# Two-layer diffusion transformer with three attention groups, modulation and feed-forward

A Trainium2 kernel in Tile, and a series of changes to it. Each change is traced through the code, then its result is given.

The kernel runs two transformer layers over 512 sequence and 256 context tokens, with features on the partitions, and keeps operands as high and low halves in one large tile `R` so that `gemm_step` can form each product from three matmuls. Weights are loaded through `raw` tiles and, except those of the modulation, split by `split_one` into a two-slot ring or a fixed place named in `DEST`, and looked up through `chunk`. `attn` is a software pipeline over units: one turn exponentiates `u`, normalises `u1`, transposes `u2` into `PT` and, after the last block of a head in one of the two streams, multiplies by V in `av(u3)`; projection and output matmuls are emitted between its yields. `wo_first`, `wo_second`, `ln`, `pair` and `ffn_out` then do the output projection, the normalisation and the feed-forward part. The framework orders overlapping accesses to a tile in the order in which the code emits them, and rotating tags with few slots bound how far work runs ahead.

## The inputs

The reference program's inputs, by name, type and shape:

~~~text
x: float32 [1, 512, 1024]
c: float32 [1, 1024]
ctx: float32 [1, 256, 1024]
c_ctx: float32 [1024]
w_ada: float32 [2, 1024, 6144]
b_ada: float32 [2, 6144]
w_in: float32 [2, 1024, 2560]
w_o: float32 [2, 1024, 1024]
sink: float32 [2, 6]
lam_q1: float32 [2, 32]
lam_k1: float32 [2, 32]
lam_q2: float32 [2, 32]
lam_k2: float32 [2, 32]
subln_g: float32 [2, 64]
na_bias: float32 [2, 6, 15, 31]
ln1_g: float32 [2, 1024]
ln1_b: float32 [2, 1024]
w_ffn_in: float32 [2, 1024, 5632]
w_ffn_out: float32 [2, 2816, 1024]
ln2_g: float32 [2, 1024]
ln2_b: float32 [2, 1024]
~~~

## The kernel

This version passes the check below. Parts that the changes do not touch are left out, as marked.

~~~python
import math
from contextlib import ExitStack
import numpy as np
import concourse.bass as bass
import concourse.tile as tile
from concourse import mybir
from concourse._compat import with_exitstack
F32 = mybir.dt.float32
F32R = mybir.dt.float32r
BF16 = mybir.dt.bfloat16
AF = mybir.ActivationFunctionType
ALU = mybir.AluOpType
AX = mybir.AxisListType
P = 128
D = 1024
KD = 8
SEQ = 512
CTX = 256
NT = SEQ + CTX
DEPTH = 2
DFF = 2816
KF = 22
NEG = -1e30
EPS = 1e-5
ALPHA = (2.0 * DEPTH) ** 0.25
QS = {"a": 0.125, "b": 32.0 ** -0.5, "c": 0.125}
PROJ = [("ak", 0), ("aq", 0), ("av", 0), ("aq", 1), ("aq", 2)]
# ... lines 28 to 31 left out
PROJ_COL = {"aq": 0, "ak": 384, "av": 512, "bq": 640, "bk": 896, "bv": 1152, "cq": 1408, "ck": 1792, "cv": 2176}
NPROJ = len(PROJ)
H0 = 0
G0 = 12288
VR, VSL = G0, 1536
QR, QSL = VR + 3 * VSL, 1536
KR, KSL = QR + 2 * QSL, 1536
# ... lines 39 to 41 left out
RTOT = W0 + 2 * WSL
SM = {}
_c = 0
for _n, _w in (("cT", 16), ("b_ada", 96), ("sink", 12), ("subg", 2), ("ln", 64), ("lam", 256)):
    SM[_n] = (_c, _w)
    _c += _w
NSM = _c
def ffn_out_blocks(l):
    if l == 0:
        return [(f, k) for half in range(2) for f in range(KD) for k in range(11 * half, 11 * half + 11)]
    return [(f, k) for f in range(KD) for k in range(KF)]
@with_exitstack
def hybrid_dit_kernel(ctx: ExitStack, tc, xc, small, cbc, w_ada, w_in, w_o, w_fi, w_fo, cbias, rope, consts, out):
    nc = tc.nc
    cp = ctx.enter_context(tc.tile_pool(name="cp", bufs=1))
    pp = ctx.enter_context(tc.tile_pool(name="pp", bufs=3))
    tp = ctx.enter_context(tc.tile_pool(name="tp", bufs=4))
    rp = ctx.enter_context(tc.tile_pool(name="rp", bufs=3))
    st = ctx.enter_context(tc.tile_pool(name="st", bufs=16))
    dp = ctx.enter_context(tc.tile_pool(name="dp", bufs=1, space=bass.MemoryType.DRAM))
    ps = ctx.enter_context(tc.tile_pool(name="ps", bufs=1, space=bass.MemoryType.PSUM))
    R = cp.tile([P, RTOT], F32R, name="R")
    OZ = cp.tile([P, KD, NT], F32, name="OZ")
    RB = cp.tile([P, 2048], F32, name="RB")
    MK = cp.tile([P, 640], F32, name="MK")
    ident = cp.tile([P, P], F32, name="ident")
    bones = cp.tile([P, P], F32, name="bones")
    ones32 = cp.tile([P, 32], F32, name="ones32")
    mean_w = cp.tile([P, P], F32, name="mean_w")
    sm = cp.tile([P, NSM - 256], F32, name="sm")
    cs32 = cp.tile([P, KD, 32], F32, name="cs32")
    mod = [cp.tile([P, 2, 48], F32, name=f"mod{l}") for l in range(DEPTH)]
    ab = cp.tile([P, DEPTH, 2, 2, 2, KD], F32, name="ab")
    gp = cp.tile([P, DEPTH, 2, 2, KD], F32, name="gp")
    lam = cp.tile([P, DEPTH], F32, name="lam")
    nsink = cp.tile([P, 12], F32, name="nsink")
    gs = cp.tile([P, DEPTH], F32, name="gs")
    epsb = cp.tile([P, 1], F32, name="epsb")
    def G():
        return ps.tile([P, 512], F32, tag="g", name="g", bufs=2)
    def X():
        return ps.tile([P, 512], F32, tag="x", name="x", bufs=2)
    def SB():
        return ps.tile([P, 1024], F32, tag="s", name="s", bufs=2)
    x2d = dp.tile([KD, P, SEQ], F32, name="x2d")
    def T():
        return tp.tile([P, 512], F32, tag="t", name="t")
    def PT_(n=NT):
        return pp.tile([P, NT], F32, tag="P", name="P")[:, 0:n]
    def S1(n=1):
        return st.tile([P, 4], F32, tag="s", name="s")[:, 0:n]
    def smc(name, off=0, n=None):
        c, w = SM[name]
        return sm[:, c + off:c + off + (w - off if n is None else n)]
    def rows(base, stride):
        def f(k, part, c0, n):
            o = base + (2 * k + part) * stride + c0
            return R[:, o:o + n]
        return f
    h_nt = rows(H0, NT)
    h_sq = rows(H0, SEQ)
    g_l = [rows(G0, NT), rows(8192, SEQ)]
    o_l = [h_nt, h_sq]
    ADA_PROJ = {}
# ... lines 106 to 139 left out
    DEST = {("o", 0, 2): G0, ("o", 0, 3): EV0, ("o", 0, 4): QR, ("o", 0, 5): QR + 2048, ("o", 0, 6): QR + 4096,
# ... lines 141 to 148 left out
    RAW = 3
# ... lines 150 to 153 left out
    def load_to(i):
        while state["dma"] < min(i, len(chunks)):
            j = state["dma"]
            kind, l, n = chunks[j]
            t = rp.tile([P, 1024], F32, tag="raw", name="raw")
            nc.sync.dma_start(out=t, in_=src[kind][l, n])
            raw[j] = t
            state["dma"] += 1
    def split_one(key):
        j = pos[key]
        kind, l, n = key
        load_to(j + 1)
        t = raw.pop(j)
        if key in DEST:
            o = DEST[key]
        else:
            o = W0 + (state["slot"] % 2) * WSL
            state["slot"] += 1
            owner[o] = key
        hi, lo = R[:, o:o + 1024], R[:, o + 1024:o + 2048]
        sc = 0.125 if kind == "in" and PROJ[n][0] in ("aq", "cq") else 1.0
        nc.scalar.activation(out=hi, in_=t, func=AF.Copy, scale=sc)
        nc.vector.scalar_tensor_tensor(out=lo, in0=t, scalar=sc, in1=hi.bitcast(F32), op0=ALU.mult, op1=ALU.subtract)
        split[key] = (o, hi, lo)
    def chunk(key, pre=True):
        j = pos[key]
        if j > state["last"]:
            state["last"] = j
        if key not in split:
            split_one(key)
        o, hi, lo = split[key]
        assert key in DEST or owner[o] == key, key
        if state["w"] != key:
            state["w"] = key
            if pre and key in wnext:
                presplit(wnext[key])
            load_to(state["last"] + 1 + RAW)
        return hi, lo
    def presplit(key):
        if key not in split and pos[key] < state["dma"] + 1 and pos[key] - state["last"] <= RAW:
            split_one(key)
    def raw_chunk(key):
        j = pos[key]
        assert j > state["last"], (key, chunks[state["last"]])
        state["last"] = j
        load_to(j + 1)
        t = raw.pop(j)
        load_to(j + RAW)
        return t
    def mm(outp, lhsT, rhs, start, stop):
        nc.tensor.matmul(out=outp, lhsT=lhsT, rhs=rhs, start=start, stop=stop)
    def gemm_step(wh, wl, kk, src_, k, c0, nn, outp, first, last):
        a, b = wh[:, kk * P:(kk + 1) * P], wl[:, kk * P:(kk + 1) * P]
        mh, ml = src_(k, 0, c0, nn), src_(k, 1, c0, nn)
        mm(outp, a, mh, first, False)
        mm(outp, a, ml, False, False)
        mm(outp, b, mh, False, last)
        return 3 * 0.2165 * nn / 512
    deferred = []
    def flush_deferred():
        while deferred:
            deferred.pop(0)()
    def weave(main, side, lead=0.0):
        tm, ts = 0.0, -lead
        side = iter(side)
        alive = True
        for q in main:
            tm += q
            while alive and ts <= tm:
                try:
                    ts += next(side)
                except StopIteration:
                    alive = False
        for _ in side:
            pass
    def drain(g):
        for _ in g:
            pass
    def ada_pe(c):
# ... lines 233 to 240 left out
        def fin():
            nc.tensor.transpose(out=b[:, 0:P], in_=a, identity=ident)
            r = S1(2)
            nc.vector.tensor_reduce(out=r, in_=b[:, 0:P].rearrange("p (g m) -> p m g", g=4)[:, 0:2, :], axis=AX.X, op=ALU.add)
            nc.vector.tensor_scalar(out=mod[0][:, :, c], in0=r, scalar1=smc("b_ada", c, 1),
                                    scalar2=1.0 if c // 8 in (1, 4) else 0.0, op0=ALU.add, op1=ALU.add)
        return fin
    def ada_dve(c):
        t = raw_chunk(("ada", 1, c))
        for s in range(2 if c < 16 else 1):
            nc.vector.tensor_tensor_reduce(out=T().bitcast(BF16), in0=t, in1=RB[:, 1024 * s:1024 * s + 1024], scale=1.0,
                                           scalar=smc("b_ada", 48 + c, 1), op0=ALU.mult, op1=ALU.add,
                                           accum_out=mod[1][:, s, c:c + 1])
        if c in (15, 39):
            v = mod[1][:, :, c - 7:c + 1] if c == 15 else mod[1][:, 0, c - 7:c + 1]
            nc.vector.tensor_scalar(out=v, in0=v, scalar1=1.0, scalar2=None, op0=ALU.add)
    def rsqrt(o, v, t):
        nc.scalar.activation(out=o, in_=v, func=AF.Sqrt)
        nc.vector.reciprocal(out=o, in_=o)
        nc.vector.scalar_tensor_tensor(out=t, in0=v, scalar=-0.5, in1=o, op0=ALU.mult, op1=ALU.mult)
        nc.vector.tensor_tensor(out=t, in0=t, in1=o, op=ALU.mult)
        nc.vector.scalar_tensor_tensor(out=o, in0=t, scalar=1.5, in1=o, op0=ALU.add, op1=ALU.mult)
    def modc(l, s, which, f):
        c = 8 * which + f
        return mod[l][:, s, c:c + 1]
    def lnp(l, which):
        return smc("ln", l * 32 + which * 8, 8)
    def make_ab(l, ln, s, ml, scx, shx):
        g, b = lnp(l, 2 * ln), lnp(l, 2 * ln + 1)
        sc = mod[ml][:, s, 8 * scx:8 * scx + 8]
        sh = mod[ml][:, s, 8 * shx:8 * shx + 8]
        nc.vector.tensor_tensor(out=ab[:, l, ln, s, 0, :], in0=g, in1=sc, op=ALU.mult)
        t = st.tile([P, 8], F32, tag="s8", name="s8", bufs=2)
        nc.vector.tensor_tensor(out=t, in0=b, in1=sc, op=ALU.mult)
        nc.vector.tensor_tensor(out=ab[:, l, ln, s, 1, :], in0=t, in1=sh, op=ALU.add)
    def make_gate(l, w):
        ns = 2 if l == 0 else 1
        c = 16 if w == 0 else 40
        nc.vector.tensor_scalar(out=gp[:, l, w, 0:ns, :], in0=mod[l][:, 0:ns, c:c + 8], scalar1=1.0 / ALPHA, scalar2=None, op0=ALU.mult)
    class Sums:
        t = None
        def get(self):
            if self.t is None:
                self.t = SB()
            return self.t
    def resid(l, w, f, s, c0, n, acc, sb):
        z = OZ[:, f, c0:c0 + n]
        nc.vector.scalar_tensor_tensor(out=z, in0=acc, scalar=gp[:, l, w, s, f:f + 1], in1=z, op0=ALU.mult, op1=ALU.add)
        q = T()[:, 0:n]
        nc.scalar.activation(out=q, in_=z, func=AF.Square)
        def sums():
            j = f % 4
            for o, v in ((0, z), (512, q)):
                nc.tensor.matmul(out=sb.get()[32 * j:32 * j + 32, o:o + n], lhsT=ones32, rhs=v,
                                 start=(f < 4), stop=(f >= 4), tile_position=(0, 32 * j))
        deferred.append(sums)
    def ln(l, w, s, c0, n, sb, last=False):
        hd = h_sq if (l == 1 and w == 0) else h_nt
        su, sq = sb.get()[:, 0:n], sb.get()[:, 512:512 + n]
        t1, t2 = T()[:, 0:n], T()[:, 0:n]
        nc.scalar.copy(out=t1, in_=su)
        nc.scalar.copy(out=t2, in_=sq)
        yield 1.2 * n / 512
        mm(su, mean_w, t1, True, True)
        mm(sq, mean_w, t2, True, True)
        m2 = T()[:, 0:n]
        nc.scalar.activation(out=m2, in_=su, func=AF.Square)
        nc.vector.tensor_tensor(out=m2, in0=sq, in1=m2, op=ALU.subtract)
        nc.vector.tensor_scalar(out=m2, in0=m2, scalar1=0.0, scalar2=EPS / ALPHA ** 2, op0=ALU.max, op1=ALU.add)
        rs, mr = PT_(n), PT_(n)
        rsqrt(rs, m2, mr)
        nc.vector.tensor_tensor(out=mr, in0=su, in1=rs, op=ALU.mult)
        yield 3.5 * n / 512
        for f in range(KD):
            z = OZ[:, f, c0:c0 + n]
            nc.vector.tensor_tensor(out=z, in0=z, in1=rs, op=ALU.mult)
            nc.vector.tensor_tensor(out=z, in0=z, in1=mr, op=ALU.subtract)
            if last:
                o = T()[:, 0:n]
                nc.scalar.activation(out=o, in_=z, func=AF.Identity, scale=lnp(l, 2)[:, f:f + 1], bias=lnp(l, 3)[:, f:f + 1])
                nc.sync.dma_start(out=out[f, :, c0:c0 + n], in_=o)
                yield 1.4 * n / 512
                continue
            A, B = ab[:, l, w, s, 0, f:f + 1], ab[:, l, w, s, 1, f:f + 1]
            hi, lo = hd(f, 0, c0, n), hd(f, 1, c0, n)
            t = T()[:, 0:n]
            nc.vector.tensor_scalar(out=t, in0=z, scalar1=A, scalar2=B, op0=ALU.mult, op1=ALU.add)
            nc.scalar.copy(out=hi, in_=t)
            nc.vector.tensor_tensor(out=lo, in0=t, in1=hi.bitcast(F32), op=ALU.subtract)
            if w == 0 or s == 0:
                nc.gpsimd.tensor_scalar(out=z, in0=z, scalar1=lnp(l, 2 * w)[:, f:f + 1], scalar2=lnp(l, 2 * w + 1)[:, f:f + 1],
                                        op0=ALU.mult, op1=ALU.add)
                if w == 1:
                    nc.sync.dma_start(out=x2d[f], in_=z)
            yield 2.3 * n / 512
    scr = {}
    done = set()
    def perm_q(a):
        return a.rearrange("p (r j c) -> p j r c", r=8, j=4)
    def out_q(a):
        return a.rearrange("p (j r c) -> p j r c", j=4, r=8)
    def c_order(o, i):
        i4 = i.rearrange("p (r c) -> p r c", c=64)[:, :, 8:56].rearrange("p r (t c) -> p t r c", c=16)
        ie = i.rearrange("p (r e c) -> p r e c", r=8, c=8)[:, :, 0:8:7, :]
        return ((o[:, 0:384].rearrange("p (t r c) -> p t r c", r=8, c=16), i4),
                (o[:, 384:512].rearrange("p (r e c) -> p r e c", r=8, c=8), ie))
    ev_i = [0]
    def ev_slot():
        o = EV0 + (ev_i[0] % 2) * EVSL
        ev_i[0] += 1
        return o
# ... lines 352 to 354 left out
    def proj(l, n, only=None, pre=True):
        kind, i = PROJ[n]
        grp, typ = kind
        key = (l, kind, i)
        wh, wl = chunk(("in", l, n), pre)
        streams = [(0, 0, SEQ)]
        if l == 0 or typ != "q":
# ... lines 362 to 373 left out
        elif key not in scr:
            scr[key] = dp.tile([P, 2, NT], F32R, name=f"scr_{l}_{kind}_{i}")
        final = streams[-1][0] == 1 or (l == 1 and typ == "q")
        for s, c0, nn in streams:
# ... lines 378 to 382 left out
            if typ == "v":
# ... lines 384 to 389 left out
                def vfin(t=t, s=s, nn=nn, vs=vs, key=key):
# ... lines 391 to 395 left out
                    V = R[:, vs:vs + VSL].rearrange("p (k h t d) -> p k h t d", k=6, h=2, t=2)
# ... lines 397 to 439 left out
    def heads(l):
        out_ = []
        for h in range(6):
            out_.append(("a", h))
        for h in range(4):
            out_.append(("b", h))
        for h in range(6):
            out_.append(("c", h))
        return out_
    def needs(l, grp, h):
        if grp == "a":
            return [(l, "ak", 0), (l, "aq", h // 2)]
        return [(l, grp + "k", h // 2), (l, grp + "q", h // 2)]
    def load_head(l, grp, h):
# ... lines 454 to 459 left out
        if grp == "b":
# ... lines 461 to 464 left out
            Q = R[:, qsl:qsl + 2 * NT].rearrange("p (m n) -> p m n", m=2)
            K = R[:, ksl:ksl + 2 * NT].rearrange("p (m n) -> p m n", m=2)
# ... lines 467 to 476 left out
        if grp == "c" or h % 3 == 0:
            ksl = KR + (k_i[0] % 2) * KSL
            k_i[0] += 1
            K = R[:, ksl:ksl + 2 * NT].rearrange("p (m n) -> p m n", m=2)
# ... lines 481 to 489 left out
    def load_bias(l, h):
        o = (cb_i[0] % 2) * 768
        cb_i[0] += 1
        cbs[(l, h)] = o
        nc.sync.dma_start(out=RB[:, o:o + 768], in_=cbias[l, h])
    class Unit:
        pass
    def attn(l):
# ... lines 498 to 510 left out
        def load_upto(i, force):
            while loaded[0] <= min(i, len(hl) - 1):
                g, h = hl[loaded[0]]
                ok = all(x in done for x in needs(l, g, h))
                if not ok:
                    return False
                load_head(l, g, h)
                loaded[0] += 1
            return True
        def scores(u):
            PF = u.S = SB()
# ... lines 522 to 538 left out
            K = [R[:, ksl + e * NT:ksl + (e + 1) * NT] for e in range(2)]
# ... lines 540 to 545 left out
            if g == "a":
                w = list(range(max(b - 1, 0), min(b + 1, 3) + 1))
                W = P * len(w)
# ... lines 549 to 596 left out
        def expo(u):
            if u.grp == "b":
                nc.scalar.activation(out=u.P[:, 0:u.n], in_=u.S[:, u.sp:u.sp + u.n], func=AF.Exp, bias=u.nm, accum_out=u.sum)
            else:
                pv = u.P[:, 0:u.ne]
                nc.scalar.activation(out=pv, in_=pv, func=AF.Exp, scale=-1.0, bias=u.nm, accum_out=u.sum)
        def norm(u, prev):
            r = S1()
            nc.vector.reciprocal(out=r, in_=u.sum)
            pv = u.P[:, 0:u.n]
            if u.grp != "b":
                nc.vector.tensor_scalar(out=pv, in0=pv, scalar1=r, scalar2=None, op0=ALU.mult)
                return
            if u.m == 0:
                u.r = r
                return
            c1 = S1()
            nc.vector.tensor_tensor(out=c1, in0=r, in1=lam[:, l:l + 1], op=ALU.mult)
            nc.vector.tensor_scalar(out=pv, in0=pv, scalar1=c1, scalar2=None, op0=ALU.mult)
            nc.vector.scalar_tensor_tensor(out=pv, in0=prev.P[:, 0:u.n], scalar=prev.r, in1=pv, op0=ALU.mult, op1=ALU.subtract)
        PT = R[:, PT0:PT0 + 6144].rearrange("p (t k q) -> p t k q", t=2, k=6)
        def transp(u):
            k = u.kts
            if len(k) == 4 and k[1] - k[0] == 1:
                grps = [(0, 4, None)]
            elif len(k) == 2:
                grps = [(0, 2, 1)]
            elif len(k) == 6:
                grps = [(0, 3, 1), (3, 3, 1)]
            else:
                nw = len(k) - 2
                grps = [(0, nw, k[1] - k[0]), (nw, 2, 1)]
            qc = slice(u.b * P, (u.b + 1) * P)
            los = []
            bk = None
            for i0, n, sd in grps:
                if bk is None or len(k) > 4:
                    bk, off = X(), 0
                iv = bk[:, off:off + n * P]
                for i in range(n):
                    nc.tensor.transpose(out=iv[:, i * P:(i + 1) * P], in_=u.P[:, (i0 + i) * P:(i0 + i + 1) * P], identity=ident)
                off += n * P
                ovs = []
                for t in range(2):
                    if sd is None:
                        base = PT[:, t, k[i0]:k[i0] + 1, qc]
                        ov = bass.AP(tensor=base.tensor, offset=base.offset,
                                     ap=[list(base.ap[0]), [(k[2] - k[0]) * 512, 2], [512, 2], [1, P]])
                    else:
                        ov = PT[:, t, k[i0]:k[i0] + sd * (n - 1) + 1:sd, qc]
                    ovs.append(ov)
                if sd is None:
                    iv = iv.rearrange("p (a k q) -> p a k q", a=2, k=2)
                else:
                    iv = iv.rearrange("p (k q) -> p k q", q=P)
                nc.scalar.copy(out=ovs[0], in_=iv)
                los.append((ovs[1], iv, ovs[0]))
            return los
        def transp_lo(los):
            for o, iv, h in los:
                nc.vector.tensor_tensor(out=o, in0=iv, in1=h.bitcast(F32), op=ALU.subtract)
        def av(u):
            g, h = u.grp, u.h
            if g == "a":
                vs, hh = vslot[(l, "av", 0)], h // 3
                ot = h // 2
            elif g == "b":
                vs, hh = vslot[(l, "bv", h // 2)], h % 2
                ot = 3 + h // 2
            else:
                vs, hh = vslot[(l, "cv", h // 2)], h % 2
                ot = 5 + h // 2
            vuse[vs] -= 1
            V = R[:, vs:vs + VSL].rearrange("p (k h d) -> p k h d", k=6, h=2)
            ab_ = X()
            pieces = []
            if u.s == 1:
                nq = 256
                for i in range(2):
                    pieces.append((4 + i, PT[:, :, i, 0:256], ab_[:, 0:256]))
            else:
                nq = 512
                for kt in (4,):
                    pieces.append((kt, PT[:, :, kt, :], ab_[:, :]))
                for kt in range(4):
                    if g == "a":
                        q0, q1 = max(kt - 1, 0) * P, (min(kt + 1, 3) + 1) * P
                        pieces.append((kt, PT[:, :, kt, q0:q1], ab_[:, q0:q1]))
                    elif g == "b":
                        pieces.append((kt, PT[:, :, kt, :], ab_[:, :]))
                    elif kt < 3:
                        pieces.append((kt, PT[:, :, kt, kt * P:(kt + 2) * P], ab_[:, kt * P:(kt + 2) * P]))
                    else:
                        pieces.append((kt, PT[:, :, kt, :].rearrange("p t (b q) -> p t b q", q=P)[:, :, 0:4:3, :],
                                       ab_[:, :].rearrange("p (b q) -> p b q", q=P)[:, 0:4:3, :]))
            if u.s == 0:
                pieces.append((5, PT[:, :, 5, :], ab_[:, :]))
            for i, (kt, pv, ov) in enumerate(pieces):
                for t in range(2):
                    mm(ov, V[:, kt, hh, :], pv[:, t], i == 0 and t == 0, i == len(pieces) - 1 and t == 1)
            a = 64 * (h % 2)
            t = T()
            nc.scalar.copy(out=t[0:64, 0:nq], in_=ab_[64:128, 0:nq])
            o = OZ[a:a + 64, ot, (0 if u.s == 0 else SEQ):(SEQ if u.s == 0 else NT)]
            i0, i1 = ab_[0:64, 0:nq], t[0:64, 0:nq]
            if g == "c" and u.s == 0:
                o, i0, i1 = perm_q(o), out_q(i0), out_q(i1)
            nc.vector.tensor_tensor(out=o, in0=i0, in1=i1, op=ALU.add)
            ocount[(l, ot)] = ocount.get((l, ot), 0) + 1
            if ocount[(l, ot)] == (4 if l == 0 else 2):
                if ot in (3, 4):
                    b_norm(ot)
                else:
                    odone[(l, ot)] = True
        def b_norm(k):
            cs = [(0, SEQ)] + ([(SEQ, CTX)] if l == 0 else [])
            for c0, n in cs:
                def step(c0=c0, n=n):
                    q = T()[:, 0:n]
                    bb = X()[:, 0:n]
                    z = OZ[:, k, c0:c0 + n]
                    nc.scalar.activation(out=q, in_=z, func=AF.Square)
                    nc.tensor.matmul(out=bb, lhsT=bones, rhs=q, start=True, stop=True)
                    nc.scalar.activation(out=q, in_=bb, func=AF.Identity, scale=1.0 / 64, bias=epsb)
                    rs, t = T()[:, 0:n], T()[:, 0:n]
                    rsqrt(rs, q, t)
                    nc.vector.tensor_tensor(out=z, in0=z, in1=rs, op=ALU.mult)
                    if c0 == cs[-1][0]:
                        odone[(l, k)] = True
                later.append(step)
        N = len(units)
        later = []
        def get(i):
            return units[i] if 0 <= i < N else None
        def prep(u):
            hi_ = hidx[(u.grp, u.h)]
            if u.first:
                while not load_upto(hi_, True):
                    yield "need"
            else:
                load_upto(hi_ + 1, False)
            scores(u)
        yield from prep(units[0])
        for ti in range(N + 3):
            u, u1, u2, u3, nx = get(ti), get(ti - 1), get(ti - 2), get(ti - 3), get(ti + 1)
            if u is not None:
                rowmax(u)
                expo(u)
            yield "fill"
            if nx is not None:
                yield from prep(nx)
            else:
                att["s_done"] = u is None
            if u3 is not None and u3.lastb:
                g, h = u3.grp, u3.h
                vk = (l, g + "v", 0 if g == "a" else h // 2)
                while vk not in done:
                    yield "need"
                av(u3)
            los = []
            if u2 is not None and not (u2.grp == "b" and u2.m == 0):
                los = transp(u2)
            transp_lo(los)
            if u1 is not None:
                norm(u1, u2)
            if later and ti % 4 == 0:
                later.pop(0)()
            yield "fill"
    def n_fills(l):
        return 2 * ((6 if l == 0 else 4) * (6 + 8 + 6) + 3)
    def conv_o(l, k):
        for c0, n in ((0, SEQ),) + (((SEQ, CTX),) if l == 0 else ()):
            z = OZ[:, k, c0:c0 + n]
            hi, lo = o_l[l](k, 0, c0, n), o_l[l](k, 1, c0, n)
            b = k in (3, 4)
            sc = gs[:, l:l + 1] if b else 1.0
            nc.scalar.activation(out=hi, in_=z, func=AF.Identity if b else AF.Copy, scale=sc)
            nc.vector.scalar_tensor_tensor(out=lo, in0=z, scalar=sc, in1=hi.bitcast(F32), op0=ALU.mult, op1=ALU.subtract)
        if l == 0:
            nc.sync.dma_start(out=OZ[:, k, :], in_=xc[k])
        else:
            nc.sync.dma_start(out=OZ[:, k, 0:SEQ], in_=x2d[k])
    def wo_first(l, s, c0, nn, sb):
        make_gate(l, 0)
        conv = 0
        act = []
        nf = 0
        while nf < KD or act:
            while conv < KD and odone.get((l, conv)):
                conv_o(l, conv)
                conv += 1
            while len(act) < 2 and nf < KD:
                wh, wl = chunk(("o", l, nf), nf < KD - 1)
                act.append([nf, 0, G()[:, 0:nn], wh, wl])
                nf += 1
            a = next((q for q in act if q[1] < conv), None)
            if a is None:
                yield None
                continue
            f, k, acc, wh, wl = a
            yield gemm_step(wh, wl, k, o_l[l], k, c0, nn, acc, k == 0, k == KD - 1)
            if k == 3:
                flush_deferred()
            a[1] += 1
            if a[1] == KD:
                act.remove(a)
                resid(l, 0, f, s, c0, nn, acc, sb)
        flush_deferred()
    def wo_second(l, s, c0, nn, sb):
        for f in range(KD):
            wh, wl = chunk(("o", l, f), False)
            acc = G()[:, 0:nn]
            for k in range(KD):
                yield gemm_step(wh, wl, k, o_l[l], k, c0, nn, acc, k == 0, k == KD - 1)
                if k == 3:
                    flush_deferred()
            resid(l, 0, f, s, c0, nn, acc, sb)
            if f < 2:
                split_one(("fi", l, f))
        flush_deferred()
    def pair(l, pr, q, streams, ada=None, pre=(True, True)):
        hs = h_nt if l == 0 else h_sq
        g = g_l[l]
        ts = {}
        for gu in range(2):
            key = ("fi", l, 2 * pr + gu)
            wh, wl = chunk(key, pre[gu])
            both = SB() if len(streams) == 2 else G()
            for i, (s, c0, nn) in enumerate(streams):
                acc = both[:, 512 * i:512 * i + nn]
                for k in range(KD):
                    yield gemm_step(wh, wl, k, hs, k, c0, nn, acc, k == 0, k == KD - 1)
                    if k == 3:
                        flush_deferred()
                if gu == 0:
                    t = T()[:, 0:nn]
                    ts[c0] = t
                    nc.scalar.activation(out=t, in_=acc, func=AF.Silu)
                else:
                    t = ts[c0]
                    nc.vector.tensor_tensor(out=t, in0=t, in1=acc, op=ALU.mult)
                    hi, lo = g(q, 0, c0, nn), g(q, 1, c0, nn)
                    nc.scalar.copy(out=hi, in_=t)
                    nc.vector.tensor_tensor(out=lo, in0=t, in1=hi.bitcast(F32), op=ALU.subtract)
            if ada is not None:
                ada()
    def ffn_out(l, kind, base, fs, k0, per, streams, res, ada=None):
        g = g_l[l]
        prev = None
        for f in fs:
            both = SB() if len(streams) == 2 else G()
            bs = [(c0, nn, both[:, 512 * i:512 * i + nn]) for i, (c0, nn) in enumerate(streams)]
            for k in range(per):
                ci, bo = divmod(base + f * per + k, 8)
                if kind is None:
                    wh, wl = chunk(("fo", l, ci), False)
                else:
                    wh, wl = chunk((kind, l, ci), (kind, ci) != ("fo2", 21))
                if ada is not None and ci != prev:
                    prev = ci
                    ada()
                for c0, nn, b in bs:
                    yield gemm_step(wh, wl, bo, g, k0 + k, c0, nn, b, k == 0, k == per - 1)
                if k == 4:
                    flush_deferred()
            for s, c0, nn, sb in res:
                acc = next(b[:, c0 - m0:c0 - m0 + nn] for m0, mn, b in bs if m0 <= c0 < m0 + mn)
                if sb is not None:
                    resid(l, 1, f, s, c0, nn, acc, sb)
                else:
                    z = OZ[:, f, c0:c0 + nn]
                    nc.vector.scalar_tensor_tensor(out=z, in0=acc, scalar=gp[:, l, 1, s, f:f + 1], in1=z,
                                                   op0=ALU.mult, op1=ALU.add)
        if res[0][3] is not None:
            flush_deferred()
    att = {"s_done": False}
    odone = {}
    ocount = {}
    def run_attention(l, gemm, total, lead):
        st_ = {"credit": 0.0, "used": 0.0, "alive": True}
        gi = iter(gemm)
        def pump():
            n = 0
            while st_["alive"] and st_["credit"] > 0.0:
                try:
                    q = next(gi)
                except StopIteration:
                    st_["alive"] = False
                    flush_deferred()
                    break
                if q is None:
                    flush_deferred()
                    st_["credit"] = 0.0
# ... lines 890 to 897 left out
        for ev in attn(l):
            if ev == "need":
                before = len(done)
                st_["credit"] = max(st_["credit"], 0.0) + 0.3
                if not pump() and len(done) == before:
                    raise RuntimeError("attention waits for a projection that never comes")
            else:
# ... lines 905 to 912 left out
    with ExitStack():
# ... lines 914 to 927 left out
        for l in range(DEPTH):
# ... lines 929 to 940 left out
            nc.vector.tensor_scalar(out=lam[:, l:l + 1], in0=lam[:, l:l + 1], scalar1=lam_init, scalar2=None, op0=ALU.add)
            nc.vector.tensor_scalar(out=gs[:, l:l + 1], in0=smc("subg", l, 1), scalar1=1.0 - lam_init, scalar2=None, op0=ALU.mult)
        L0 = [(0, 0, SEQ), (1, SEQ, CTX)]
        for k in range(KD):
            f1 = ada_pe(k)
            f2 = ada_pe(8 + k)
            x = PT_()
            nc.sync.dma_start(out=x, in_=xc[k])
            f1()
            f2()
            for s, c0, nn in L0:
                A, B = modc(0, s, 1, k), modc(0, s, 0, k)
                hi, lo = h_nt(k, 0, c0, nn), h_nt(k, 1, c0, nn)
                t = T()[:, 0:nn]
                nc.vector.tensor_scalar(out=t, in0=x[:, c0:c0 + nn], scalar1=A, scalar2=B, op0=ALU.mult, op1=ALU.add)
                nc.scalar.copy(out=hi, in_=t)
                nc.vector.tensor_tensor(out=lo, in0=t, in1=hi.bitcast(F32), op=ALU.subtract)
        nc.sync.dma_start(out=RB.rearrange("p (a n) -> p a n", a=4), in_=rope)
        nc.sync.dma_start(out=MK, in_=consts[:, P:P + 640])
        sa, sb_ = Sums(), Sums()
        def main0():
            for n in range(NPROJ):
                yield from proj(0, n)
                for c in ADA_PROJ[n]:
                    deferred.append(ada_pe(c))
                    yield 0.75
            flush_deferred()
            yield from wo_first(0, 0, 0, SEQ, sa)
        total = NPROJ * 36 * 0.2165 + 32 * 0.75 + 8.0
        run_attention(0, main0(), total, 20.0)
        nc.sync.dma_start(out=RB, in_=cbc)
        nc.scalar.activation(out=RB, in_=RB, func=AF.Silu)
        for s in range(2):
            make_ab(0, 0, s, 0, 4, 3)
        make_gate(0, 1)
        weave(wo_second(0, 1, SEQ, CTX, sb_), ln(0, 0, 0, 0, SEQ, sa))
        def lag_pairs(l, a, b, sums):
            def first():
                for pr in range(3):
                    yield from pair(l, pr, pr, [a], pre=(True, pr < 2))
            weave(first(), ln(l, 0, b[0], b[1], b[2], sums))
            for pr in range(3):
                drain(pair(l, pr, pr, [b], pre=(False, False)))
        ada_n = [0]
        def ada_next():
            if ada_n[0] < 48:
                ada_dve(ada_n[0])
                ada_n[0] += 1
        lag_pairs(0, L0[0], L0[1], sb_)
        for pr in range(3, 11):
            drain(pair(0, pr, pr, L0, ada_next))
        drain(ffn_out(0, "fo", 0, range(KD), 0, 11, [(0, SEQ), (SEQ, CTX)], [(s, c0, nn, None) for s, c0, nn in L0], ada_next))
        for pr in range(11, 22):
            drain(pair(0, pr, pr - 11, L0, ada_next))
        for s in range(2):
            make_ab(0, 1, s, 1, 1, 0)
        sa, sb_ = Sums(), Sums()
        drain(ffn_out(0, "fo", 88, range(KD), 0, 11, [(0, SEQ)], [(0, 0, SEQ, sa)]))
        weave(ffn_out(0, "fo2", 88, range(KD), 0, 11, [(SEQ, CTX)], [(1, SEQ, CTX, sb_)]), ln(0, 1, 0, 0, SEQ, sa))
        att["s_done"] = False
        nc.sync.dma_start(out=RB.rearrange("p (a n) -> p a n", a=4), in_=rope)
        def first1():
            for n in range(4):
                yield from proj(1, n, (0,))
        weave(first1(), ln(0, 1, 1, SEQ, CTX, sb_))
        sa, sb_ = Sums(), Sums()
        def main1():
            yield from proj(1, 0, (1,), False)
            yield from proj(1, 2, (1,), False)
            for n in range(4, NPROJ):
                yield from proj(1, n)
            flush_deferred()
            yield from wo_first(1, 0, 0, 256, sa)
        total = 16 * 24 * 0.2165 + 12 * 12 * 0.2165 + 8.0
        run_attention(1, main1(), total, 8.0)
        make_ab(1, 0, 0, 1, 4, 3)
        make_gate(1, 1)
        weave(wo_second(1, 0, 256, 256, sb_), ln(1, 0, 0, 0, 256, sa))
        lag_pairs(1, (0, 0, 256), (0, 256, 256), sb_)
        for pr in range(3, 22):
            drain(pair(1, pr, pr, [(0, 0, SEQ)]))
        sa, sb_ = Sums(), Sums()
        drain(ffn_out(1, "fo", 0, range(6), 0, KF, [(0, SEQ)], [(0, 0, 256, sa), (0, 256, 256, sb_)]))
        drain(ffn_out(1, "fo", 0, range(6, 8), 0, KF, [(0, 256)], [(0, 0, 256, sa)]))
        weave(ffn_out(1, None, 0, range(6, 8), 0, KF, [(256, 256)], [(0, 256, 256, sb_)]), ln(1, 1, 0, 0, 256, sa, True))
        drain(ln(1, 1, 0, 256, 256, sb_, True))
def _consts():
    f = np.float32
# ... lines 1029 to 1034 left out
    consts = np.concatenate([ident, mk], axis=1)
    rope = np.zeros((P, 4, SEQ), f)
    tpos = np.arange(SEQ)
    pos = np.stack([tpos // 64, tpos % 64]).astype(f)
    for g, hd in ((0, 64), (1, 32)):
# ... lines 1040 to 1049 left out
def _bias_index():
# ... lines 1051 to 1053 left out
    for t in range(3):
        a, b = np.meshgrid(r8, np.arange(16), indexing="ij")
        tiles.append((a.reshape(-1), (8 + 16 * t + b).reshape(-1)))
    a, e, b = np.meshgrid(r8, np.arange(2), np.arange(8), indexing="ij")
    tiles.append((a.reshape(-1), (56 * e + b).reshape(-1)))
    idx_r = np.zeros((3, P, 256), np.int64)
    idx_c = np.zeros((3, P, 256), np.int64)
# ... lines 1061 to 1071 left out
def _blocks(w, order):
    K, F = w.shape
    b = w.reshape(K // P, P, F // P, P).transpose(2, 0, 1, 3)
    fs = np.array([o[0] for o in order])
    ks = np.array([o[1] for o in order])
    b = b[fs, ks]
    return np.ascontiguousarray(b.reshape(len(order) // 8, 8, P, P).transpose(0, 2, 1, 3)).reshape(len(order) // 8, P, 1024)
def kernel(**inputs):
# ... lines 1080 to 1096 left out
    def put(name, v):
        c, w = SM[name]
        small[:, c:c + w] = v.reshape(v.shape[0], w) if v.shape[0] == P else np.broadcast_to(v.reshape(1, w), (P, w))
# ... lines 1100 to 1112 left out
    for name, v in ins:
        v = np.ascontiguousarray(v)
        arrays[f"in_{name}_dram"] = v
        args.append(nc.dram_tensor(f"in_{name}_dram", v.shape, mybir.dt.from_np(v.dtype), kind="ExternalInput").ap())
    args.append(nc.dram_tensor("out_0_dram", (KD, P, SEQ), F32, kind="ExternalOutput").ap())
# ... lines 1118 to 1123 left out
~~~

## The check

Each version is built for the chip and then run in the instruction-level simulator with its race detector on. The run must end, and the outputs must be finite and agree with the reference within bounds. A version can fail by a data race (a PSUM bank conflict among them), a semaphore race, a deadlock, NaN or inf, wrong values, a read of memory that it has not written, or a refusal by the build. The simulator fills memory that was never written with NaN and refuses most reads of bytes that still belong to an earlier tile. Tile gives a tile its slot at its first write; tiles of one tag take their slots in the order in which the code first writes them, while other ready work may be reordered; a deadlock over slots is found when the kernel is built.

## Change 1, to the kernel above

~~~diff
--- before.py
+++ after.py
@@ -804,7 +804,7 @@
         flush_deferred()
     def wo_second(l, s, c0, nn, sb):
         for f in range(KD):
-            wh, wl = chunk(("o", l, f), False)
+            wh, wl = split[("o", l, f)][1:]
             acc = G()[:, 0:nn]
             for k in range(KD):
                 yield gemm_step(wh, wl, k, o_l[l], k, c0, nn, acc, k == 0, k == KD - 1)
~~~

The change makes `wo_second` take its weight halves from `split[("o", l, f)]` directly instead of calling `chunk(("o", l, f), False)`. Two things are to be checked: whether every `("o", l, f)` entry in `split` still names intact data in `R` when `wo_second` reads it, and whether raw loads and `state` are where later `split_one` and `chunk` calls need them without the skipped `load_to`.

`wo_first` calls `chunk(("o", l, nf), nf < KD - 1)` for `nf` 0 to 7, and `chunk` runs `split_one` for any key not in `split`, so all eight entries exist before `wo_second`. The old call there found its key in `split`, had `pre` False and returned `hi, lo`; `split[("o", l, f)][1:]` is that same pair. The refills `split_one(("fi", l, f))` still follow `resid` for `f` 0 and 1. Each view is read between the same writes as in the kernel, where the assert `key in DEST or owner[o] == key` holds.

The skipped call ended in `load_to(state["last"] + 1 + RAW)`. The call for `("o", l, 7)` in `wo_first` made that request already, and `split_one` does not change `state["last"]`. The loop `while state["dma"] < min(i, len(chunks))` had nothing left to start. `state["w"]` is `("o", l, 7)` after `wo_second` either way, so `pair` enters `chunk` from the same state and the emitted instructions are the same.

Verdict: it passes the check.

Result: the version passed the check.

## Change 2, to the kernel above

This one passes the check and is taken as given; a later change starts from it.

~~~diff
--- before.py
+++ after.py
@@ -811,8 +811,6 @@
                 if k == 3:
                     flush_deferred()
             resid(l, 0, f, s, c0, nn, acc, sb)
-            if f < 2:
-                split_one(("fi", l, f))
         flush_deferred()
     def pair(l, pr, q, streams, ada=None, pre=(True, True)):
         hs = h_nt if l == 0 else h_sq
@@ -849,9 +847,9 @@
             for k in range(per):
                 ci, bo = divmod(base + f * per + k, 8)
                 if kind is None:
-                    wh, wl = chunk(("fo", l, ci), False)
+                    _, wh, wl = split[("fo", l, ci)]
                 else:
-                    wh, wl = chunk((kind, l, ci), (kind, ci) != ("fo2", 21))
+                    wh, wl = chunk((kind, l, ci))
                 if ada is not None and ci != prev:
                     prev = ci
                     ada()
~~~

## Change 3, on top of change 2

~~~diff
--- before.py
+++ after.py
@@ -50,6 +50,7 @@
     if l == 0:
         return [(f, k) for half in range(2) for f in range(KD) for k in range(11 * half, 11 * half + 11)]
     return [(f, k) for f in range(KD) for k in range(KF)]
+DBG = None
 @with_exitstack
 def hybrid_dit_kernel(ctx: ExitStack, tc, xc, small, cbc, w_ada, w_in, w_o, w_fi, w_fo, cbias, rope, consts, out):
     nc = tc.nc
@@ -254,12 +255,6 @@
         if c in (15, 39):
             v = mod[1][:, :, c - 7:c + 1] if c == 15 else mod[1][:, 0, c - 7:c + 1]
             nc.vector.tensor_scalar(out=v, in0=v, scalar1=1.0, scalar2=None, op0=ALU.add)
-    def rsqrt(o, v, t):
-        nc.scalar.activation(out=o, in_=v, func=AF.Sqrt)
-        nc.vector.reciprocal(out=o, in_=o)
-        nc.vector.scalar_tensor_tensor(out=t, in0=v, scalar=-0.5, in1=o, op0=ALU.mult, op1=ALU.mult)
-        nc.vector.tensor_tensor(out=t, in0=t, in1=o, op=ALU.mult)
-        nc.vector.scalar_tensor_tensor(out=o, in0=t, scalar=1.5, in1=o, op0=ALU.add, op1=ALU.mult)
     def modc(l, s, which, f):
         c = 8 * which + f
         return mod[l][:, s, c:c + 1]
@@ -307,8 +302,9 @@
         nc.scalar.activation(out=m2, in_=su, func=AF.Square)
         nc.vector.tensor_tensor(out=m2, in0=sq, in1=m2, op=ALU.subtract)
         nc.vector.tensor_scalar(out=m2, in0=m2, scalar1=0.0, scalar2=EPS / ALPHA ** 2, op0=ALU.max, op1=ALU.add)
+        nc.scalar.activation(out=m2, in_=m2, func=AF.Sqrt)
         rs, mr = PT_(n), PT_(n)
-        rsqrt(rs, m2, mr)
+        nc.vector.reciprocal(out=rs, in_=m2)
         nc.vector.tensor_tensor(out=mr, in0=su, in1=rs, op=ALU.mult)
         yield 3.5 * n / 512
         for f in range(KD):
@@ -704,28 +700,23 @@
             nc.vector.tensor_tensor(out=o, in0=i0, in1=i1, op=ALU.add)
             ocount[(l, ot)] = ocount.get((l, ot), 0) + 1
             if ocount[(l, ot)] == (4 if l == 0 else 2):
-                if ot in (3, 4):
-                    b_norm(ot)
-                else:
+                if ot == 4:
+                    b_norm()
+                    odone[(l, 3)] = odone[(l, 4)] = True
+                elif ot != 3:
                     odone[(l, ot)] = True
-        def b_norm(k):
-            cs = [(0, SEQ)] + ([(SEQ, CTX)] if l == 0 else [])
-            for c0, n in cs:
-                def step(c0=c0, n=n):
+        def b_norm():
+            for k in (3, 4):
+                for c0, n in ((0, SEQ),) + (((SEQ, CTX),) if l == 0 else ()):
                     q = T()[:, 0:n]
                     bb = X()[:, 0:n]
                     z = OZ[:, k, c0:c0 + n]
                     nc.scalar.activation(out=q, in_=z, func=AF.Square)
                     nc.tensor.matmul(out=bb, lhsT=bones, rhs=q, start=True, stop=True)
-                    nc.scalar.activation(out=q, in_=bb, func=AF.Identity, scale=1.0 / 64, bias=epsb)
-                    rs, t = T()[:, 0:n], T()[:, 0:n]
-                    rsqrt(rs, q, t)
-                    nc.vector.tensor_tensor(out=z, in0=z, in1=rs, op=ALU.mult)
-                    if c0 == cs[-1][0]:
-                        odone[(l, k)] = True
-                later.append(step)
+                    nc.scalar.activation(out=q, in_=bb, func=AF.Sqrt, scale=1.0 / 64, bias=epsb)
+                    nc.vector.reciprocal(out=q, in_=q)
+                    nc.vector.tensor_tensor(out=z, in0=z, in1=q, op=ALU.mult)
         N = len(units)
-        later = []
         def get(i):
             return units[i] if 0 <= i < N else None
         def prep(u):
@@ -747,24 +738,30 @@
                 yield from prep(nx)
             else:
                 att["s_done"] = u is None
+            los = []
+            if u2 is not None and not (u2.grp == "b" and u2.m == 0):
+                los = transp(u2)
+            transp_lo(los)
+            if u1 is not None:
+                norm(u1, u2)
             if u3 is not None and u3.lastb:
                 g, h = u3.grp, u3.h
                 vk = (l, g + "v", 0 if g == "a" else h // 2)
                 while vk not in done:
                     yield "need"
                 av(u3)
-            los = []
-            if u2 is not None and not (u2.grp == "b" and u2.m == 0):
-                los = transp(u2)
-            transp_lo(los)
-            if u1 is not None:
-                norm(u1, u2)
-            if later and ti % 4 == 0:
-                later.pop(0)()
             yield "fill"
     def n_fills(l):
         return 2 * ((6 if l == 0 else 4) * (6 + 8 + 6) + 3)
     def conv_o(l, k):
+        if DBG:
+            n = NT if l == 0 else SEQ
+            if k not in (3, 4):
+                nc.sync.dma_start(out=DBG[f"d_o{l}"][k], in_=OZ[:, k, 0:n])
+            else:
+                t = PT_(n)
+                nc.vector.tensor_scalar(out=t, in0=OZ[:, k, 0:n], scalar1=gs[:, l:l + 1], scalar2=None, op0=ALU.mult)
+                nc.sync.dma_start(out=DBG[f"d_o{l}"][k], in_=t)
         for c0, n in ((0, SEQ),) + (((SEQ, CTX),) if l == 0 else ()):
             z = OZ[:, k, c0:c0 + n]
             hi, lo = o_l[l](k, 0, c0, n), o_l[l](k, 1, c0, n)
@@ -786,7 +783,7 @@
                 conv_o(l, conv)
                 conv += 1
             while len(act) < 2 and nf < KD:
-                wh, wl = chunk(("o", l, nf), nf < KD - 1)
+                wh, wl = chunk(("o", l, nf))
                 act.append([nf, 0, G()[:, 0:nn], wh, wl])
                 nf += 1
             a = next((q for q in act if q[1] < conv), None)
@@ -804,7 +801,7 @@
         flush_deferred()
     def wo_second(l, s, c0, nn, sb):
         for f in range(KD):
-            wh, wl = chunk(("o", l, f), False)
+            wh, wl = split[("o", l, f)][1:]
             acc = G()[:, 0:nn]
             for k in range(KD):
                 yield gemm_step(wh, wl, k, o_l[l], k, c0, nn, acc, k == 0, k == KD - 1)
@@ -984,7 +981,12 @@
             if ada_n[0] < 48:
                 ada_dve(ada_n[0])
                 ada_n[0] += 1
+        if DBG:
+            nc.sync.dma_start(out=DBG["d_mod"][0], in_=mod[0])
         lag_pairs(0, L0[0], L0[1], sb_)
+        if DBG:
+            for f in range(KD):
+                nc.sync.dma_start(out=DBG["d_x1_0"][f], in_=OZ[:, f, :])
         for pr in range(3, 11):
             drain(pair(0, pr, pr, L0, ada_next))
         drain(ffn_out(0, "fo", 0, range(KD), 0, 11, [(0, SEQ), (SEQ, CTX)], [(s, c0, nn, None) for s, c0, nn in L0], ada_next))
@@ -1014,6 +1016,9 @@
         make_ab(1, 0, 0, 1, 4, 3)
         make_gate(1, 1)
         weave(wo_second(1, 0, 256, 256, sb_), ln(1, 0, 0, 0, 256, sa))
+        if DBG:
+            nc.sync.dma_start(out=DBG["d_mod"][1], in_=mod[1])
+            nc.sync.dma_start(out=DBG["d_x2"], in_=x2d)
         lag_pairs(1, (0, 0, 256), (0, 256, 256), sb_)
         for pr in range(3, 22):
             drain(pair(1, pr, pr, [(0, 0, SEQ)]))
~~~

The change computes inverse roots by `Sqrt` and `reciprocal`, runs `b_norm` at once for both tiles, moves `av(u3)` after `transp(u2)`, relaxes presplitting in `wo_first`, and adds `DBG` dumps. Two things are to be checked: whether `PT` still holds the head of `u3` when `av` reads it, and whether the presplit after `("o", l, 7)` writes only parts of `R` that are free.

`PT` is one view of `R`, 2 × 6 × 512, shared by all heads. `transp(u)` writes columns `slice(u.b * P, (u.b + 1) * P)` of the unit's key tiles, and `av(u3)` reads all blocks after the `lastb` unit. In group `a`, the unit after it is a block 0: a sequence block 0 has window tiles 0 and 1, and a context block is read back from tiles 0 and 1 too. `transp(u2)` therefore writes columns 0 to 127 of these tiles, now before `av(u3)` reads tile 0 over columns 0 to 255. The read is ordered after the write, so the first 128 queries use another unit's weights.

At the second place `pre` is true for `("o", l, 7)`, so `presplit` may split the next key while `wo_second` still has to read all `o` halves. The ring has two slots, and reading `split` directly bypasses the assert `owner[o] == key`. Any fault from this comes later: the `chunk` call with `nf` at 7 comes only after six products finish, each needing `conv` at 8, so every head has already passed `av`.

Verdict: it gives wrong values.

Result: the version gave wrong values.

~~~text
output 0 (1, 512, 1024): relative error 5.611e-01 (under 2e-2 is asked for); farthest at (0, 376, 67): -15.342238426208496 for 1.5178401470184326
~~~

## Change 4, to the kernel above

This one passes the check and is taken as given; some later changes start from it.

~~~diff
--- before.py
+++ after.py
@@ -704,14 +704,14 @@
             nc.vector.tensor_tensor(out=o, in0=i0, in1=i1, op=ALU.add)
             ocount[(l, ot)] = ocount.get((l, ot), 0) + 1
             if ocount[(l, ot)] == (4 if l == 0 else 2):
-                if ot in (3, 4):
-                    b_norm(ot)
-                else:
+                if ot == 4:
+                    b_norm()
+                    odone[(l, 3)] = odone[(l, 4)] = True
+                elif ot != 3:
                     odone[(l, ot)] = True
-        def b_norm(k):
-            cs = [(0, SEQ)] + ([(SEQ, CTX)] if l == 0 else [])
-            for c0, n in cs:
-                def step(c0=c0, n=n):
+        def b_norm():
+            for k in (3, 4):
+                for c0, n in ((0, SEQ),) + (((SEQ, CTX),) if l == 0 else ()):
                     q = T()[:, 0:n]
                     bb = X()[:, 0:n]
                     z = OZ[:, k, c0:c0 + n]
@@ -721,11 +721,7 @@
                     rs, t = T()[:, 0:n], T()[:, 0:n]
                     rsqrt(rs, q, t)
                     nc.vector.tensor_tensor(out=z, in0=z, in1=rs, op=ALU.mult)
-                    if c0 == cs[-1][0]:
-                        odone[(l, k)] = True
-                later.append(step)
         N = len(units)
-        later = []
         def get(i):
             return units[i] if 0 <= i < N else None
         def prep(u):
@@ -759,8 +755,6 @@
             transp_lo(los)
             if u1 is not None:
                 norm(u1, u2)
-            if later and ti % 4 == 0:
-                later.pop(0)()
             yield "fill"
     def n_fills(l):
         return 2 * ((6 if l == 0 else 4) * (6 + 8 + 6) + 3)
~~~

## Change 5, on top of change 4

This one passes the check and is taken as given; a later change starts from it.

~~~diff
--- before.py
+++ after.py
@@ -307,8 +307,9 @@
         nc.scalar.activation(out=m2, in_=su, func=AF.Square)
         nc.vector.tensor_tensor(out=m2, in0=sq, in1=m2, op=ALU.subtract)
         nc.vector.tensor_scalar(out=m2, in0=m2, scalar1=0.0, scalar2=EPS / ALPHA ** 2, op0=ALU.max, op1=ALU.add)
+        nc.scalar.activation(out=m2, in_=m2, func=AF.Sqrt)
         rs, mr = PT_(n), PT_(n)
-        rsqrt(rs, m2, mr)
+        nc.vector.reciprocal(out=rs, in_=m2)
         nc.vector.tensor_tensor(out=mr, in0=su, in1=rs, op=ALU.mult)
         yield 3.5 * n / 512
         for f in range(KD):
@@ -717,10 +718,9 @@
                     z = OZ[:, k, c0:c0 + n]
                     nc.scalar.activation(out=q, in_=z, func=AF.Square)
                     nc.tensor.matmul(out=bb, lhsT=bones, rhs=q, start=True, stop=True)
-                    nc.scalar.activation(out=q, in_=bb, func=AF.Identity, scale=1.0 / 64, bias=epsb)
-                    rs, t = T()[:, 0:n], T()[:, 0:n]
-                    rsqrt(rs, q, t)
-                    nc.vector.tensor_tensor(out=z, in0=z, in1=rs, op=ALU.mult)
+                    nc.scalar.activation(out=q, in_=bb, func=AF.Sqrt, scale=1.0 / 64, bias=epsb)
+                    nc.vector.reciprocal(out=q, in_=q)
+                    nc.vector.tensor_tensor(out=z, in0=z, in1=q, op=ALU.mult)
         N = len(units)
         def get(i):
             return units[i] if 0 <= i < N else None
~~~

## Change 6, on top of change 4

~~~diff
--- before.py
+++ after.py
@@ -717,10 +717,10 @@
                     z = OZ[:, k, c0:c0 + n]
                     nc.scalar.activation(out=q, in_=z, func=AF.Square)
                     nc.tensor.matmul(out=bb, lhsT=bones, rhs=q, start=True, stop=True)
-                    nc.scalar.activation(out=q, in_=bb, func=AF.Identity, scale=1.0 / 64, bias=epsb)
-                    rs, t = T()[:, 0:n], T()[:, 0:n]
-                    rsqrt(rs, q, t)
-                    nc.vector.tensor_tensor(out=z, in0=z, in1=rs, op=ALU.mult)
+                    v, t = PT_(n), PT_(n)
+                    nc.scalar.activation(out=v, in_=bb, func=AF.Identity, scale=1.0 / 64, bias=epsb)
+                    rsqrt(q, v, t)
+                    nc.vector.tensor_tensor(out=z, in0=z, in1=q, op=ALU.mult)
         N = len(units)
         def get(i):
             return units[i] if 0 <= i < N else None
~~~

The change has `b_norm` take its variance and scratch tiles `v` and `t` from `PT_` instead of `T`, and writes the inverse root into `q`. Two things are to be checked: whether the three `pp` slots and the `X` banks can be released in order while `u`, `u1` and `u2` still hold `P` tiles, and whether `q` is free for `rsqrt` once the `bones` matmul has read it.

Tag `P` has three slots. In the turn where `av(u3)` completes tile 4, `u.P` has been filled by `expo(u)`, and `u1.P` and `u2.P` on the two turns before. `heads` puts the `c` heads next, so `transp(u2)` reads `u2.P`, but it stands after `av(u3)`; `u1.P` and `u.P` are transposed on later turns. All three slots are taken when the first step of `b_norm` must write `v`.

Layer 0 has four steps, and tag `x` has two banks. The `bb` tiles of steps one and two take both, and each is released only by the activation that writes its own step's `v`. The `bones` matmul of step three waits for a bank, and `bk` of `transp(u2)` comes after step four in the same tag. The circle closes: `v` needs the slot of `u2.P`, `u2.P` needs transposes into `bk`, `bk` needs a bank held by `bb`, and `bb` needs the activation into `v`.

`q` is no obstacle, since `rsqrt` writes it after the matmul has read it, but no `rsqrt` here ever starts.

Verdict: it deadlocks.

Result: the version deadlocked.

~~~text
DeadlockException: Deadlock detected!
Tile P_3854 (needed by I-3856, InstActivation from kernel.py::721) is waiting for a slot of tag 'P' (without tag= or offset=, a tile's tag is its name) of pool 'pp' (bufs=3); all of that tag's slots are held by P_3753, P_3797, P_3829.
Tile x_3877 (needed by I-3879, InstMatmult from kernel.py::719) is waiting for a slot of tag 'x' (without tag= or offset=, a tile's tag is its name) of pool 'ps' (bufs=2); all of that tag's slots are held by x_3851, x_3864.
Tile s_3953 (needed by I-3954, InstMatmult from kernel.py::204) is waiting for a slot of tag 's' (without tag= or offset=, a tile's tag is its name) of pool 'ps' (bufs=2); all of that tag's slots are held by s_3837, s_3929.
[cut]
~~~

## Change 7, on top of change 5

~~~diff
--- before.py
+++ after.py
@@ -254,12 +254,6 @@
         if c in (15, 39):
             v = mod[1][:, :, c - 7:c + 1] if c == 15 else mod[1][:, 0, c - 7:c + 1]
             nc.vector.tensor_scalar(out=v, in0=v, scalar1=1.0, scalar2=None, op0=ALU.add)
-    def rsqrt(o, v, t):
-        nc.scalar.activation(out=o, in_=v, func=AF.Sqrt)
-        nc.vector.reciprocal(out=o, in_=o)
-        nc.vector.scalar_tensor_tensor(out=t, in0=v, scalar=-0.5, in1=o, op0=ALU.mult, op1=ALU.mult)
-        nc.vector.tensor_tensor(out=t, in0=t, in1=o, op=ALU.mult)
-        nc.vector.scalar_tensor_tensor(out=o, in0=t, scalar=1.5, in1=o, op0=ALU.add, op1=ALU.mult)
     def modc(l, s, which, f):
         c = 8 * which + f
         return mod[l][:, s, c:c + 1]
@@ -743,18 +737,18 @@
                 yield from prep(nx)
             else:
                 att["s_done"] = u is None
+            los = []
+            if u2 is not None and not (u2.grp == "b" and u2.m == 0):
+                los = transp(u2)
+            transp_lo(los)
+            if u1 is not None:
+                norm(u1, u2)
             if u3 is not None and u3.lastb:
                 g, h = u3.grp, u3.h
                 vk = (l, g + "v", 0 if g == "a" else h // 2)
                 while vk not in done:
                     yield "need"
                 av(u3)
-            los = []
-            if u2 is not None and not (u2.grp == "b" and u2.m == 0):
-                los = transp(u2)
-            transp_lo(los)
-            if u1 is not None:
-                norm(u1, u2)
             yield "fill"
     def n_fills(l):
         return 2 * ((6 if l == 0 else 4) * (6 + 8 + 6) + 3)
@@ -798,15 +792,13 @@
         flush_deferred()
     def wo_second(l, s, c0, nn, sb):
         for f in range(KD):
-            wh, wl = chunk(("o", l, f), False)
+            wh, wl = split[("o", l, f)][1:]
             acc = G()[:, 0:nn]
             for k in range(KD):
                 yield gemm_step(wh, wl, k, o_l[l], k, c0, nn, acc, k == 0, k == KD - 1)
                 if k == 3:
                     flush_deferred()
             resid(l, 0, f, s, c0, nn, acc, sb)
-            if f < 2:
-                split_one(("fi", l, f))
         flush_deferred()
     def pair(l, pr, q, streams, ada=None, pre=(True, True)):
         hs = h_nt if l == 0 else h_sq
@@ -843,9 +835,9 @@
             for k in range(per):
                 ci, bo = divmod(base + f * per + k, 8)
                 if kind is None:
-                    wh, wl = chunk(("fo", l, ci), False)
+                    _, wh, wl = split[("fo", l, ci)]
                 else:
-                    wh, wl = chunk((kind, l, ci), (kind, ci) != ("fo2", 21))
+                    wh, wl = chunk((kind, l, ci))
                 if ada is not None and ci != prev:
                     prev = ci
                     ada()
~~~

The change deletes `rsqrt`, moves `av(u3)` after `transp(u2)` and `norm(u1, u2)`, drops the early `fi` splits, and simplifies weight lookups in `wo_second` and `ffn_out`. Two things are to be checked: whether the presplit after `("fo2", 0, 21)` leaves every part of `R` still to be read untouched, and whether `PT` still holds the data of the head of `u3` when `av` reads it.

`("fo2", 0, 21)` holds blocks 168 to 175, and `ffn_out` with `base` 88 reaches it at `f` = 7, `k` = 3. The presplit allowed there is emitted after `run_attention(0, main0(), total, 20.0)` has emitted all of layer 0's attention. Whatever part of `R` it writes, it cannot act on those heads.

`PT` has one copy of its 2 × 6 × 512 columns. When `u3` is a `lastb` unit, its four or two blocks lie in `PT`, and `u2` is block 0 of the next head or stream. By the `pieces` list, a `c` head's block 0 lives in columns 0 to 127 of tiles 0, 3, 4 and 5, and a context block 0 in those columns of tiles 0 and 1. Either way, if `u2` is in group `a` or `c`, `transp(u2)` overwrites columns 0 to 127 of tile 0. It is now emitted first, and `av(u3)` then reads tile 0 over columns 0 to 255. The overlap on `R` makes that read wait for the new data. The first 128 queries of the finished head are multiplied by its own V with foreign weights, and `OZ` receives wrong sums.

Verdict: it gives wrong values.

Result: the version gave wrong values.

~~~text
output 0 (1, 512, 1024): relative error 1.310e-01 (under 2e-2 is asked for); farthest at (0, 4, 136): -3.1168696880340576 for -0.22985917329788208
~~~
